# A change to a kernel

A Trainium2 kernel in Tile. Each change is traced through the code before it is run; then its result is given, and at the end why.

## The inputs

From the reference program:

~~~python
D_MODEL = 2048
BATCH = 1
SEQ = 512
DEPTH = 1
GRID_W = 64
HEAD_DIM = 128
N_Q_HEADS = 8
N_KV_HEADS = 2
Q_PER_KV = N_Q_HEADS // N_KV_HEADS
ATTN_W = N_Q_HEADS * HEAD_DIM
KV_W = N_KV_HEADS * HEAD_DIM
ROPE_THETA = 10000.0
Q_BLOCK = 128
HYENA_W = D_MODEL - ATTN_W
HYENA_GROUPS = 8
HYENA_ORDER = 2
SHORT_TAPS = 3
FILTER_EMB = 33
FILTER_HIDDEN = 64
DECAY_TARGET = 1e-2
FAST_DECAY_PCT = 0.3
SLOW_DECAY_PCT = 1.5
IN_W = (HYENA_ORDER + 1) * HYENA_W + ATTN_W + 2 * KV_W + 2 * D_MODEL
D_FF = -(-8 * D_MODEL // (3 * 256)) * 256
EPS = 1e-6
kernel_name = "hybrid_hyena_gqa_gated_encoder"
_drawn_inputs = setup_inputs
def setup_inputs(seed: int = 0) -> dict:
    key = jax.random.key(seed)
    ks = jax.random.split(key, 32)
    f32 = jnp.float32
    def dense(k, shape, fan_in):
        return jax.random.normal(k, (DEPTH,) + shape, f32) * (fan_in ** -0.5)
    def gain(k, n):
        return 1.0 + 0.05 * jax.random.normal(k, (DEPTH, n), f32)
    def small(k, shape):
        return 0.01 * jax.random.normal(k, (DEPTH,) + shape, f32)
    return {
        "x": jax.random.normal(ks[0], (BATCH, SEQ, D_MODEL), f32),
        "mix_norm_g": gain(ks[1], D_MODEL),
        "w_in": dense(ks[2], (D_MODEL, IN_W), D_MODEL),
        "b_gate": small(ks[3], (2 * D_MODEL,)),
        "hy_conv_w": dense(ks[4], (SHORT_TAPS, (HYENA_ORDER + 1) * HYENA_W), SHORT_TAPS),
        "hy_conv_b": small(ks[5], ((HYENA_ORDER + 1) * HYENA_W,)),
        "flt_w1": dense(ks[6], (FILTER_EMB, FILTER_HIDDEN), FILTER_EMB),
        "flt_b1": small(ks[7], (FILTER_HIDDEN,)),
        "flt_w2": dense(ks[8], (FILTER_HIDDEN, FILTER_HIDDEN), FILTER_HIDDEN),
        "flt_b2": small(ks[9], (FILTER_HIDDEN,)),
        "flt_w3": dense(ks[10], (FILTER_HIDDEN, FILTER_HIDDEN), FILTER_HIDDEN),
        "flt_b3": small(ks[11], (FILTER_HIDDEN,)),
        "flt_w4": dense(ks[12], (FILTER_HIDDEN, 2 * HYENA_W), FILTER_HIDDEN),
        "flt_freq": gain(ks[13], FILTER_HIDDEN),
        "hy_bias": jax.random.normal(ks[14], (DEPTH, HYENA_W), f32),
        "q_norm_g": gain(ks[15], HEAD_DIM),
        "k_norm_g": gain(ks[16], HEAD_DIM),
        "w_br_hyena": dense(ks[17], (HYENA_W, D_MODEL), HYENA_W),
        "w_br_attn": dense(ks[18], (ATTN_W, D_MODEL), ATTN_W),
        "w_out": dense(ks[19], (D_MODEL, D_MODEL), D_MODEL),
        "ffn_norm_g": gain(ks[20], D_MODEL),
        "w_ffn_gate": dense(ks[21], (D_MODEL, D_FF), D_MODEL),
        "w_ffn_up": dense(ks[22], (D_MODEL, D_FF), D_MODEL),
        "w_ffn_down": dense(ks[23], (D_FF, D_MODEL), D_FF),
    }
def setup_inputs(seed=0):
    import zlib
    import numpy as np
    out = dict(_drawn_inputs(seed))
    spreads = {}
    factors = {'b_gate': 22.102,
     'hy_conv_b': 6.436,
     'flt_b1': 8.0,
     'flt_b2': 8.0,
     'flt_b3': 8.0,
     'flt_freq': 8.0,
     'q_norm_g': 8.0,
     'k_norm_g': 8.0}
    for name, (base, spread) in spreads.items():
        noise = np.random.default_rng([zlib.crc32(name.encode()), seed]).standard_normal(out[name].shape)
        drawn = base * np.exp(spread * noise) if base else spread * noise
        out[name] = __import__('jax').numpy.asarray(drawn.astype(out[name].dtype))
    for name, factor in factors.items():
        out[name] = (out[name] * factor).astype(out[name].dtype)
    return out
~~~

## The kernel

This version passes the check below. Parts that the changes do not touch are left out, as marked.

~~~python
import math
from collections import deque
import numpy as np
import concourse.bass as bass
import concourse.tile as tile
from concourse import mybir
from concourse.masks import make_identity
F32 = mybir.dt.float32
F32R = mybir.dt.float32r
AF = mybir.ActivationFunctionType
ALU = mybir.AluOpType
AX = mybir.AxisListType
P = 128
S = 512
D = 2048
KT = D // P
HW = 1024
HT = HW // P
NQ = 4
NTB = S // P
FF = 5632
FT = FF // P
HD = 128
EPS = 1e-6
BLK = 8
GATES_AHEAD = 3
MLP_WAIT = 22
Z_WAIT0 = 16
N_WARM = 10
XW = 2
RS_STEP = 8
K_WAIT = 20
Q_WAIT = (25, 21)
S_WAIT0 = 6
S_WAIT = 2
V_WAIT = 1
T_WAIT = 1
DOWN = (12, 16, 16)
WIDE = 4
EARLY_ACTS = 4
NEARLY = 5
C_X0, C_X1, C_HV, C_Q, C_KV, C_GH, C_GA = 0, 1024, 2048, 3072, 4096, 4608, 6656
PC = {}
# ... lines 44 to 48 left out
NPC = _n
def weight_blocks():
    def cols(name, c0, nk, k0=0, w=P):
        return [(name, (k0 + k) * P, c0, w) for k in range(nk)]
    def gates(m):
        return cols("w_in", C_GH + m * P, KT) + cols("w_in", C_GA + m * P, KT)
# ... lines 55 to 61 left out
    for c0, m in ((C_KV, None), (C_Q, 0), (C_Q + 512, 1), (None, 2)):
        out += cols("w_in", c0, KT, w=512) if c0 is not None else []
        out += gates(m) if m is not None else []
    for m in range(KT):
        out += cols("w_br_hyena", m * P, HT) + cols("w_br_attn", m * P, HT)
    def quarters(name, c0, c1):
        for half, c in ((0, c0), (0, c1), (1, c1), (1, c0)):
            out.extend((name, k * P, c, P) for k in range(half, KT, 2))
    for m in range(GATES_AHEAD, KT):
        quarters("w_in", C_GH + m * P, C_GA + m * P)
    for k in range(KT):
        out += [("w_out", k * P, m * P, P) for m in range(WIDE)]
    for m in range(WIDE, KT):
        out += cols("w_out", m * P, KT)
    for j in range(0, FT, 2):
        for name in ("w_ffn_gate", "w_ffn_up"):
            quarters(name, j * P, (j + 1) * P)
    f0 = 0
    for n in DOWN:
        first = WIDE if f0 == 0 else 0
        for k in range(n if first else 0):
            out += [("w_ffn_down", (f0 + k) * P, m * P, P) for m in range(first)]
        for m in range(first, KT):
            out += cols("w_ffn_down", m * P, n, k0=f0)
        f0 += n
    return out
def layer_kernel(tc, wpk, xT, par, flt, zemb, w4, decT, tbl, tb2, rope, qkg, out):
    nc = tc.nc
    PSUM = bass.MemoryType.PSUM
    cpool = tc.alloc_tile_pool(name="cpool", bufs=1)
    dpool = tc.alloc_tile_pool(name="dpool", bufs=1, space=bass.MemoryType.DRAM)
    wpool = tc.alloc_tile_pool(name="wpool", bufs=1)
    tpool = tc.alloc_tile_pool(name="tpool", bufs=1)
    r1 = tc.alloc_tile_pool(name="r1", bufs=1)
    r3 = tc.alloc_tile_pool(name="r3", bufs=1)
    psm = tc.alloc_tile_pool(name="psm", bufs=1, space=PSUM)
    banks = {"pool": psm, "n": 8}
    def ps_tile(name):
        return banks["pool"].tile([P, S], F32, tag="ps", bufs=banks["n"], name=name)
    def mm(out, lhsT, rhs, start, stop, **kw):
        tc.keep_in_program_order(nc.tensor.matmul(out, lhsT=lhsT, rhs=rhs, start=start, stop=stop, **kw))
    def transpose(out, src):
        tc.keep_in_program_order(nc.tensor.transpose(out, src, ident))
    side = {"queue": deque(), "cur": None, "wait": 0, "n": 0}
    def step():
        side["n"] += 1
        if side["wait"] > 0:
            side["wait"] -= 1
            return
        if side["cur"] is None:
# ... lines 112 to 114 left out
        try:
            side["wait"] = (next(side["cur"]) or 1) - 1
        except StopIteration:
            side["cur"] = None
    def flush():
        while side["cur"] is not None or side["queue"]:
            side["wait"] = 0
            step()
    def queue(gen):
        side["queue"].append(gen)
    def tmp(name):
        return tpool.tile([P, S], F32, tag="tmp", bufs=5, name=name)
    state = {"tile": 0, "pos": BLK, "hi": None, "lo": None}
    def wblk(nb=1):
        st = state
        if st["pos"] >= BLK:
            i = st["tile"]
            raw = wpool.tile([P, BLK * P], F32, tag="raw", bufs=2, name=f"wr{i}")
            hi = wpool.tile([P, BLK * P], F32R, tag="whi", bufs=3, name=f"wh{i}")
            lo = wpool.tile([P, BLK * P], F32R, tag="wlo", bufs=3, name=f"wl{i}")
            st.update(tile=i + 1, pos=0, hi=hi, lo=lo, raw=raw)
        i, n = st["tile"] - 1, XW if st["tile"] <= 2 else BLK
        if st["pos"] % n == 0:
            c = slice(st["pos"] * P, (st["pos"] + n) * P)
            nc.sync.dma_start(st["raw"][:, c], wpk[i, :, c])
            nc.scalar.copy(st["hi"][:, c], st["raw"][:, c])
            nc.vector.tensor_tensor(st["lo"][:, c], st["raw"][:, c], st["hi"][:, c].bitcast(F32), ALU.subtract)
        a = st["pos"] * P
        st["pos"] += nb
        return st["hi"][:, a:a + nb * P], st["lo"][:, a:a + nb * P]
    def mm3(ps, ah, al, bh, bl, first, last, **kw):
        mm(ps, ah, bh, first, False, **kw)
        mm(ps, ah, bl, False, False, **kw)
        mm(ps, al, bh, False, last, **kw)
    def group(ps, act, k0=0, k1=None):
        n = len(act)
        for k in range(k0, n if k1 is None else k1):
            wh, wl = wblk()
            mm3(ps, wh, wl, act[k][0], act[k][1], k == 0, k == n - 1)
            step()
    def split(pool, src, th, tl, bh, bl, name):
        hi = pool.tile([P, S], F32R, tag=th, bufs=bh, name=name + "h")
        lo = pool.tile([P, S], F32R, tag=tl, bufs=bl, name=name + "l")
        nc.scalar.copy(hi, src)
        nc.vector.tensor_tensor(lo, src, hi.bitcast(F32), ALU.subtract)
        return hi, lo
    def rsqrt(pool, a, w, name):
        y = pool.tile([P, w], F32, tag=f"rs_y{w}", bufs=2, name=name + "y")
        t = pool.tile([P, w], F32, tag=f"rs_t{w}", bufs=2, name=name + "t")
        nc.scalar.activation(t, a, AF.Sqrt)
        nc.vector.reciprocal(y, t)
        nc.vector.tensor_tensor(t, y, y, ALU.mult)
        nc.vector.tensor_tensor(t, t, a, ALU.mult)
        nc.vector.tensor_scalar(t, t, -0.5, 1.5, ALU.mult, ALU.add)
        nc.vector.tensor_tensor(y, y, t, ALU.mult)
        return y
    prm = cpool.tile([P, NPC], F32, name="prm")
    nc.scalar.dma_start(prm, par)
    warm = cpool.tile([P, 1], F32, name="warm")
    nc.vector.memset(warm, 0.0)
    nc.scalar.copy(warm, warm)
    def pcol(name, i=0):
        a = PC[name] + i
        return prm[:, a:a + 1]
    ident = cpool.tile([P, P], F32, name="ident")
# ... lines 180 to 182 left out
    def token_rstd(acc, name, res):
# ... lines 184 to 186 left out
        a = cpool.tile([P, NTB], F32, tag="tr_a", bufs=1, name=name + "a")
        nc.vector.tensor_scalar(a, ss_ps[:, :NTB], 1.0 / D, EPS, ALU.mult, ALU.add)
        r = rsqrt(cpool, a, NTB, name + "r")
        ones = tpool.tile([P, P], F32, tag="ones", bufs=1, name=name + "ones")
# ... lines 191 to 200 left out
        res["r"] = r
    def sumsq_add(acc, src, k, name):
        if k == 0:
            nc.scalar.activation(acc, src, AF.Square)
        else:
            sq = tmp(f"{name}{k}")
            nc.scalar.activation(sq, src, AF.Square)
            nc.vector.tensor_tensor(acc, acc, sq, ALU.add)
    cv = tc.alloc_tile_pool(name="cv", bufs=1)
    def cw(name, shape, tag, bufs=1, dt=F32):
        return cv.tile(shape, dt, tag=tag, bufs=bufs, name=name)
    def work(name):
        return cw(name, [P, S], "wk", 6)
# ... lines 214 to 218 left out
    def fcol(name, i=0):
        c = {"cosb": 260, "sinb": 262, "nsinb": 264, "row0": 266}[name] + i
        return fl[:, c:c + 1]
# ... lines 222 to 224 left out
    MAGIC = 12582912.0
# ... lines 226 to 256 left out
    def w4_load(q):
        w4t[q] = tmp(f"w4r{q}")
        for h in range(2):
            nc.scalar.dma_start(w4t[q][h * 64:(h + 1) * 64], w4[q])
    def w4_parts(q):
        w4r = w4t[q]
        w4h = tpool.tile([P, S], F32R, tag="tmp", bufs=5, name=f"w4h{q}")
        w4s = cw(f"w4s{q}", [P, 512], "w4s", 1, F32R)
        nc.scalar.copy(w4h[64:], w4r[64:])
        nc.scalar.copy(w4s[:64], w4r[:64])
        nc.vector.tensor_tensor(w4s[64:], w4r[64:], w4h[64:].bitcast(F32), ALU.subtract)
        w4t[q] = w4s
    def filter_gen(q):
# ... lines 270 to 322 left out
        kd[q] = dpool.tile([S, S], F32, tag=f"kd{q}", bufs=1, name=f"kd{q}")
        for k in range(2):
# ... lines 325 to 334 left out
            E, O = tmp(f"ke{q}{k}"), tmp(f"ko{q}{k}")
# ... lines 336 to 341 left out
            for i, src in enumerate((E, O)):
                K = work(f"K{q}{k}{i}")
# ... lines 344 to 357 left out
    def conv_gen(q):
# ... lines 359 to 361 left out
        zl, zf_l, _ = zst[q]
# ... lines 363 to 371 left out
        def inverse(k):
            yhi, ylo = ys[k]
            for c in range(2):
                for h in range(2):
                    hsl = slice(h * 256, (h + 1) * 256)
                    csl = slice(h * 256 + c * P, h * 256 + (c + 1) * P)
                    o = ab[c][:, hsl]
                    mm(o, yhi[:, csl], Th[k][:, hsl], k == 0 and h == 0, False, skip_group_check=True)
                    mm(o, yhi[:, csl], Tl[k][:, hsl], False, False, skip_group_check=True)
                    mm(o, ylo[:, csl], Th[k][:, hsl], False, k == 3, skip_group_check=True)
        for k in range(4):
            ks = slice(k * P, (k + 1) * P)
            K = work(f"K{q}{k}")
# ... lines 385 to 421 left out
    for k in range(KT):
        xr = r3.tile([P, S], F32, tag="r", bufs=16, name=f"xr{k}")
        nc.sync.dma_start(xr, xT[k])
        hi = r1.tile([P, S], F32R, tag="hi", bufs=16, name=f"xh{k}")
        lo = r1.tile([P, S], F32R, tag="lo", bufs=16, name=f"xl{k}")
        nc.scalar.activation(hi, xr, AF.Copy, scale=pcol("mixg", k))
        nc.vector.scalar_tensor_tensor(lo, xr, pcol("mixg", k), hi.bitcast(F32), ALU.mult, ALU.subtract)
# ... lines 429 to 437 left out
    for j in range(4):
        for lst, i in ((Th, 0), (Tl, 1)):
            t = r3.tile([P, S], F32R, tag="r", bufs=16, name=f"T{i}{j}")
# ... lines 441 to 448 left out
    rbc = cpool.tile([P, S], F32, tag="bc", bufs=1, name="rbc")
# ... lines 450 to 456 left out
    for _ in gen:
        pass
    rstd = rs1["r"]
    def short_conv(ps, cidx, name, o):
        u = tmp(name + "u")
        nc.vector.tensor_tensor(u, ps, rbc, ALU.mult)
        nc.scalar.activation(o, u, AF.Identity, bias=pcol("cb", cidx), scale=pcol("cw", 24 + cidx))
        nc.vector.scalar_tensor_tensor(o[:, 1:], u[:, :S - 1], pcol("cw", cidx), o[:, 1:], ALU.mult, ALU.add)
        nc.vector.scalar_tensor_tensor(o[:, :S - 1], u[:, 1:], pcol("cw", 48 + cidx), o[:, :S - 1],
                                       ALU.mult, ALU.add)
        return o
    for q in range(NQ):
# ... lines 469 to 492 left out
        for c in range(2):
# ... lines 494 to 496 left out
            x0st[ct] = short_conv(p0, ct, f"x0{ct}", r3.tile([P, S], F32, tag="r", bufs=16, name=f"yh{ct}"))
    SCALE = HD ** -0.5
    def chunk(name):
        ps = [ps_tile(f"{name}{tb}") for tb in range(NTB)]
        for k in range(KT):
            wh, wl = wblk(4)
            for tb in range(NTB):
                tsl = slice(tb * P, (tb + 1) * P)
                xh, xl = xg[k][0][:, tsl], xg[k][1][:, tsl]
                mm(ps[tb], xh, wh, k == 0, False)
                mm(ps[tb], xh, wl, False, False)
                mm(ps[tb], xl, wh, False, k == KT - 1)
                step()
        return ps
# ... lines 511 to 513 left out
    at = tc.alloc_tile_pool(name="at", bufs=1)
    ats = tc.alloc_tile_pool(name="ats", bufs=1)
    def aw(name, shape, tag, bufs=1, dt=F32):
        return at.tile(shape, dt, tag=tag, bufs=bufs, name=name)
    rstd2 = ats.tile([P, NTB], F32, name="rstd2")
    nc.vector.tensor_tensor(rstd2, rstd, rstd, ALU.mult)
    nc.vector.tensor_scalar(rstd2, rstd2, 1.0 / HD, None, ALU.mult)
    def rope_tables(i, name):
        rp = aw("rp" + name, [P, 2, NTB, HD], "rp")
        gain = aw("gain" + name, [P, 2, HD], "gain")
        nc.scalar.dma_start(rp, rope)
        nc.scalar.dma_start(gain, qkg[i])
        for j in range(2):
            for tb in range(NTB):
                nc.gpsimd.tensor_tensor(rp[:, j, tb, :], rp[:, j, tb, :], gain[:, j, :], ALU.mult)
        return rp
    def norm_rope(ps, nh, rp, name):
        w = nh * HD
        ss = ats.tile([P, NTB, nh], F32, tag=f"nss{nh}", bufs=1, name=f"{name}ss")
# ... lines 533 to 561 left out
        return outs
    def head_T(src, h, th, tl, b, name):
        tp = ps_tile(name + "p")
        for tb in range(NTB):
            transpose(tp[:, tb * P:(tb + 1) * P], src[tb][:, h * HD:(h + 1) * HD])
        return split(at, tp, th, tl, b, b, name)
    kT, ya = [], []
    def k_gen(kr):
        yield K_WAIT
        for h in range(2):
            kT.append(head_T(kr, h, "kTh", "kTl", 2, f"kT{h}"))
            yield 2
    def attend_gen(g, qr):
# ... lines 575 to 580 left out
        last = None
        def scores(u):
# ... lines 583 to 585 left out
            for tb in (2 * pair, 2 * pair + 1):
# ... lines 587 to 590 left out
                sm = ats.tile([P, 4], F32, tag="sm", bufs=4, name="sm" + n)
# ... lines 592 to 601 left out
        def turn(u):
            pt[u] = []
            for s2 in range(2):
                tp = ps_tile(f"pt{g}{u}{s2}")
                for i, st in enumerate((2 * s2, 2 * s2 + 1)):
                    for b in range(2):
                        transpose(tp[:, (2 * i + b) * P:(2 * i + b + 1) * P], pr[u][b][:, st * P:(st + 1) * P])
                pt[u].append(split(at, tp, "pth", "ptl", 4, 4, f"pt{g}{u}{s2}s"))
        def values(u):
# ... lines 611 to 619 left out
            if pair == 1:
                y = r3.tile([P, S], F32, tag="r", bufs=16, name=f"ya{g}{h}")
# ... lines 622 to 643 left out
    gd = [[dpool.tile([P, S], F32, tag=f"gd{i}{m}", bufs=1, name=f"gd{i}{m}") for m in range(GATES_AHEAD)]
          for i in range(2)]
    def gate_pair(m):
        for i in range(2):
            gp = ps_tile(f"g{i}{m}")
            group(gp, xg)
            t = tmp(f"gt{i}{m}")
            nc.vector.tensor_tensor(t, gp, rbc, ALU.mult)
            nc.scalar.activation(t, t, AF.Sigmoid, bias=pcol("bgate", i * KT + m))
            nc.gpsimd.dma_start(gd[i][m], t)
# ... lines 654 to 658 left out
    H = 256
    NP = KT // 2
    SQ = 7 * H
    NRAW = 6
    ngain = cpool.tile([P, P], F32, name="ngain")
    for i, name in enumerate(("ffng", "mixg")):
        nc.vector.tensor_scalar(ngain[:, i * KT:(i + 1) * KT], prm[:, PC[name]:PC[name] + KT], -1.0, None, ALU.mult)
    bd = [[dpool.tile([P, S], F32, tag=f"bd{i}{m}", bufs=1, name=f"bd{i}{m}") for m in range(KT)] for i in range(2)]
    md = [dpool.tile([P, S], F32, tag=f"md{m}", bufs=1, name=f"md{m}") for m in range(KT)]
    x2d = [dpool.tile([P, S], F32, tag=f"x2d{m}", bufs=1, name=f"x2d{m}") for m in range(KT)]
    actd = [dpool.tile([P, S], F32, tag=f"actd{j}", bufs=1, name=f"actd{j}") for j in range(FT)]
    def seven(nm, gi):
        gain = ("ffng", "mixg")[gi]
        late, xs, raws = {}, [None] * NP, {"n": 0}
        def ev(name):
            return wq.tile([P, H], F32, tag="ev", bufs=6, name=nm + name)
        def x_sums(p, xe, xo):
            V = vp.tile([P, SQ], F32, tag="V", bufs=3, name=f"{nm}V{p}")
            b12 = ev(f"b12{p}")
            v = [V[:, i * H:(i + 1) * H] for i in range(7)]
            ge, go = pcol(gain, 2 * p), pcol(gain, 2 * p + 1)
            ngo = ngain[:, gi * KT + 2 * p + 1:gi * KT + 2 * p + 2]
            nc.scalar.activation(v[0], xe[:, :H], AF.Copy, scale=ge)
            nc.scalar.activation(b12, xe[:, H:], AF.Copy, scale=ge)
            nc.vector.tensor_tensor(v[2], b12, v[0], ALU.subtract)
            nc.scalar.activation(v[1], xo[:, :H], AF.Copy, scale=go)
            nc.scalar.activation(v[5], xo[:, H:], AF.Copy, scale=ngo)
            nc.vector.scalar_tensor_tensor(v[4], v[5], -1.0, b12, ALU.mult, ALU.subtract)
            nc.vector.scalar_tensor_tensor(v[3], v[4], -1.0, v[0], ALU.mult, ALU.subtract)
            nc.vector.scalar_tensor_tensor(v[6], v[3], -1.0, v[1], ALU.mult, ALU.subtract)
            return V
        def x_split(p, V, cuts):
            pool = xa if p < NEARLY else late["xb"]
            X = pool.tile([P, 2 * SQ], F32R, tag="X", bufs=NEARLY if p < NEARLY else NP - NEARLY, name=f"{nm}X{p}")
            X4 = X.rearrange("p (i h t) -> p i h t", i=7, h=2)
            V3 = V.rearrange("p (i t) -> p i t", i=7)
            for a, b in zip(cuts, cuts[1:]):
                nc.scalar.copy(X4[:, a:b, 0, :], V3[:, a:b])
                nc.vector.tensor_tensor(X4[:, a:b, 1, :], V3[:, a:b], X4[:, a:b, 0, :].bitcast(F32), ALU.subtract)
            xs[p] = X
        def raw_tile(i, name):
            n = raws["n"] % NRAW
            raws["n"] += 1
            if n < 2:
                t = wpool.tile([P, BLK * P], F32, tag="raw", bufs=2, name=name)
            elif n < NRAW - 1:
                t = wq.tile([P, BLK * P], F32, tag="rb", bufs=NRAW - 3, name=name)
            else:
                t = late["rc"].tile([P, BLK * P], F32, tag="rc", bufs=1, name=name)
            nc.sync.dma_start(t, wpk[i])
            return t
        def group_raws(n):
            t = {}
            for q, name in ((0, "a11"), (3, "a12"), (1, "a21"), (2, "a22")) if n == 0 else \
                    ((0, "a11"), (1, "a21"), (2, "a22"), (3, "a12")):
                t[name] = raw_tile(raws["base"] + 4 * n + q, f"{nm}{name}_{n}")
            return t
        def wsum(name, a, b):
            t = late["sg"].tile([P, BLK * P], F32, tag="sg", bufs=3, name=nm + name)
            nc.vector.tensor_tensor(t, a, b, ALU.add)
            return t
        def wsplit(w, name, pool=wpool, bufs=3):
            hi = pool.tile([P, BLK * P], F32R, tag="whi", bufs=bufs, name=f"{nm}wh{name}")
            lo = pool.tile([P, BLK * P], F32R, tag="wlo", bufs=bufs, name=f"{nm}wl{name}")
            nc.scalar.copy(hi, w)
            nc.vector.tensor_tensor(lo, w, hi.bitcast(F32), ALU.subtract)
            return hi, lo
        def product(bank, hl, i, first, p0=0, p1=NP):
            hi, lo = hl
            for p in range(p0, p1):
                x = xs[p][:, i * 2 * H:(i + 1) * 2 * H]
                mm(bank, hi[:, p * P:(p + 1) * P], x, first and p == 0, False, skip_group_check=True)
            for p in range(p0, p1):
                x = xs[p][:, i * 2 * H:(i * 2 + 1) * H]
                mm(bank[:, H:], lo[:, p * P:(p + 1) * P], x, False, p == NP - 1, skip_group_check=True)
        def fold(name, b):
            t = ev(name)
            nc.scalar.copy(t, b[:, :H])
            nc.vector.tensor_tensor(t, b[:, H:], t, ALU.add)
            return t
        def run(groups, rows, c_tiles, finish, sums=None, side_pool=None, norm=None, tail=None):
            raws["base"] = state["tile"]
            banks["pool"].release()
            psf = tc.alloc_tile_pool(name="psf" + nm, bufs=1, space=PSUM, reuse_waits="tile")
            banks.update(pool=psf, n=3)
            def bank(b, n):
                return psf.tile([P, S], F32, tag=b, bufs=2 if b == "x" else 1, name=f"{nm}{b}{n}")
            def pool(name, **kw):
                return tc.alloc_tile_pool(name=nm + name, bufs=1, reuse_waits="tile", **kw)
            for n in range(groups):
                w0 = group_raws(n)
                z, y, x = (bank(b, n) for b in "zyx")
                if tail and n == groups - 1:
                    next(tail)
                if n == 0:
                    h11 = wsplit(w0["a11"], "a11_0")
                    product(x, h11, 0, True, 0, NEARLY)
                    h12 = wsplit(w0["a12"], "a12_0")
                    product(z, h12, 1, True, 0, NEARLY)
                    for p in rows:
                        p.release()
# ... lines 760 to 794 left out
                c0, c1 = c_tiles(n, late["cp"])
# ... lines 796 to 799 left out
                nc.vector.tensor_tensor(c0[:, H:], v16, y[:, H:], ALU.subtract)
                s3 = wsum(f"s3_{n}", w0["a11"], w0["a21"])
                product(x, wsplit(s3, f"s3_{n}"), 4, False)
                nc.vector.tensor_tensor(v5, v5, x[:, :H], ALU.subtract)
                nc.vector.tensor_tensor(c1[:, H:], v5, x[:, H:], ALU.subtract)
                if n > 0:
                    product(z, wsplit(w0["a12"], f"a12_{n}"), 1, True)
                nc.vector.tensor_tensor(v1, z[:, :H], v1, ALU.add)
                nc.vector.tensor_tensor(c0[:, :H], z[:, H:], v1, ALU.add)
                product(x, wsplit(w0["a22"], f"a22_{n}"), 6, False)
                if norm and n == 0:
                    for _ in rs2:
                        pass
                if tail and n == groups - 1:
                    tail.send(late["sg"])
                d = ev(f"d_{n}")
                nc.scalar.activation(d, x[:, :H], AF.Copy, scale=-1.0)
                nc.vector.tensor_tensor(c1[:, :H], d, x[:, H:], ALU.subtract)
                finish(n, (c0, c1))
            state.update(tile=raws["base"] + 4 * groups, pos=BLK)
            for name in ("cp", "rc", "xb"):
                late[name].release()
            return late["sg"]
        V = {}
        return x_sums, x_split, V, run
    flush()
    ats.release()
# ... lines 827 to 830 left out
    pad = tc.alloc_tile_pool(name="pad", bufs=1, side="right", reuse_waits="tile")
    pad_t = pad.tile([P, 112], F32, name="pad_t")
    nc.vector.memset(pad_t, 0.0)
    wq = tc.alloc_tile_pool(name="wq", bufs=1, side="right", reuse_waits="tile")
    xa = tc.alloc_tile_pool(name="xa", bufs=1, side="right", reuse_waits="tile")
    vp = tc.alloc_tile_pool(name="vp", bufs=1, side="right", reuse_waits="tile")
    x_sums, x_split, V, run = seven("g", 1)
    def x_rows(k):
        t = tmp(f"xg{k}")
        nc.scalar.dma_start(t, xT[k])
        nc.vector.tensor_tensor(t, t, rbc, ALU.mult)
        return t
    for m in range(KT):
        gs = []
        for i, src in enumerate((yhs, yas)):
# ... lines 846 to 859 left out
        elif m >= GATES_AHEAD and m - GATES_AHEAD < NP:
            p = m - GATES_AHEAD
            V[p] = x_sums(p, x_rows(2 * p), x_rows(2 * p + 1))
            if p < NEARLY:
                x_split(p, V[p], (0, 7))
    def gate_finish(n, c):
        m = n + GATES_AHEAD
        for i, t in enumerate(c):
            nc.scalar.activation(t, t, AF.Sigmoid, bias=pcol("bgate", i * KT + m))
            b = tmp(f"br{i}{m}")
            nc.scalar.dma_start(b, bd[i][m])
            nc.vector.tensor_tensor(t, t, b, ALU.mult)
        nc.vector.tensor_tensor(c[0], c[0], c[1], ALU.add)
        nc.gpsimd.dma_start(md[m], c[0])
    def c_gates(n, cp):
        return [cp.tile([P, S], F32, tag="c", bufs=4, name=f"gc{i}_{n}") for i in range(2)]
    ms, mraw = [], []
    def m_load(m):
        mraw.append(tmp(f"mg{m}"))
        nc.scalar.dma_start(mraw[m], md[m])
    def m_split(m, pool, tag, bufs):
        hl = pool.tile([P, 2 * S], F32R, tag=tag, bufs=bufs, name=f"ms{m}")
        nc.scalar.copy(hl[:, :S], mraw[m])
        nc.vector.tensor_tensor(hl[:, S:], mraw[m], hl[:, :S].bitcast(F32), ALU.subtract)
        ms.append((hl[:, :S], hl[:, S:]))
    def m_first():
        for m in range(3):
            m_load(m)
        pool = yield
        for m in range(3):
            m_split(m, pool, "sg", 3)
        yield
    sgp = run(KT - GATES_AHEAD, [r1], c_gates, gate_finish, tail=m_first())
    banks["pool"].release()
    pso = tc.alloc_tile_pool(name="pso", bufs=1, space=PSUM, reuse_waits="tile")
    banks.update(pool=pso, n=8)
    r1 = tc.alloc_tile_pool(name="r1o", bufs=1, reuse_waits="tile")
    for m in range(3, KT):
        m_load(m)
        m_split(m, r1, "ms", KT - 3)
    vp = tc.alloc_tile_pool(name="vpf", bufs=1, side="right", reuse_waits="tile")
    x_sums, x_split, V, run = seven("f", 0)
    xt = []
    acc2 = None
    def o_rest(m, op):
        t = tmp(f"x2{m}")
        nc.scalar.dma_start(t, xT[m])
        nc.vector.tensor_tensor(t, op, t, ALU.add)
        nc.gpsimd.dma_start(x2d[m], t)
        xt.append(t)
        if m % 2:
            p = m // 2
            if p < NP - 1:
                V[p] = x_sums(p, xt[m - 1], xt[m])
            if p < NEARLY:
                x_split(p, V[p], (0, 7))
        if m < KT - 1:
            sumsq_add(acc2, t, m, "x2sq")
# ... lines 918 to 922 left out
    acc2 = tmp("acc2")
# ... lines 924 to 930 left out
    rbc2 = cpool.tile([P, S], F32, tag="bc", bufs=1, name="rbc2")
    acts, gated = {}, {}
    def act_tile(j, pool, bufs):
        t = pool.tile([P, 2 * S], F32R, tag="act", bufs=bufs, name=f"act{j}")
        acts[j] = (t[:, :S], t[:, S:])
        return acts[j]
    def act_split(j, src, pool, bufs):
        hi, lo = act_tile(j, pool, bufs)
        nc.scalar.copy(hi, src)
        nc.vector.tensor_tensor(lo, src, hi.bitcast(F32), ALU.subtract)
    def early_pool():
        nonlocal ea
        ea = tc.alloc_tile_pool(name="ea", bufs=1, side="right", reuse_waits="tile")
    def c_ffn(n, cp):
        return [tmp(f"c{i}_{n}") if n % 2 else cp.tile([P, S], F32, tag="c", bufs=4, name=f"c{i}_{n}")
                for i in range(2)]
    def swiglu(n, c):
        j, up = n // 2 * 2, n % 2
        if not up:
            for t in c:
                nc.vector.tensor_tensor(t, t, rbc2, ALU.mult)
                nc.scalar.activation(t, t, AF.Silu)
            gated[j] = c
            return
        for i, (t, g) in enumerate(zip(c, gated.pop(j))):
            nc.vector.tensor_tensor(t, t, g, ALU.mult)
            if j + i < EARLY_ACTS:
                act_split(j + i, t, ea, EARLY_ACTS)
            else:
                nc.gpsimd.dma_start(actd[j + i], t)
    ea = None
    sgp = run(FT, [r1, sgp], c_ffn, swiglu, sums=lambda: x_sums(NP - 1, xt[-2], xt[-1]), side_pool=early_pool,
        norm=lambda: sumsq_add(acc2, xt[-1], KT - 1, "x2sq"))
    sgp.release()
    banks["pool"].release()
    psd = tc.alloc_tile_pool(name="psd", bufs=1, space=PSUM, reuse_waits="tile")
    banks.update(pool=psd, n=8)
    r3 = tc.alloc_tile_pool(name="r3d", bufs=1, reuse_waits="tile")
    r1 = tc.alloc_tile_pool(name="r1d", bufs=1, reuse_waits="tile")
    NA = DOWN[0] - EARLY_ACTS
    def act_load(j, pool, bufs):
        t = tmp(f"actr{j}")
        nc.scalar.dma_start(t, actd[j])
        act_split(j, t, pool, bufs)
    dacc = [None] * KT
    def down(ci, f0, n, m, dp, done=False):
        last = ci == len(DOWN) - 1
        if ci == 0:
            dacc[m] = r3.tile([P, S], F32, tag="r", bufs=16, name=f"dacc{m}")
        if last:
            x2t = tmp(f"x2r{m}")
            nc.scalar.dma_start(x2t, x2d[m])
            nc.vector.tensor_tensor(dacc[m], dacc[m], rbc2, ALU.mult)
            nc.vector.tensor_tensor(dacc[m], dacc[m], x2t, ALU.add)
        if not done:
            group(dp, [acts[j] for j in range(f0, f0 + n)])
        if ci == 0:
            nc.scalar.copy(dacc[m], dp)
        elif not last:
            nc.vector.tensor_tensor(dacc[m], dacc[m], dp, ALU.add)
        else:
            t = tmp(f"dt{m}")
            nc.vector.tensor_tensor(t, dp, rbc2, ALU.mult)
            nc.vector.tensor_tensor(dacc[m], dacc[m], t, ALU.add)
            nc.sync.dma_start(out[m], dacc[m])
    f0 = 0
    for ci, n in enumerate(DOWN):
        if ci == 0:
            for j in range(EARLY_ACTS, n):
                act_load(j, r1, NA)
            dps = [ps_tile(f"d0{m}") for m in range(WIDE)]
            for k in range(n):
                for dp in dps:
                    wh, wl = wblk()
                    mm3(dp, wh, wl, acts[k][0], acts[k][1], k == 0, k == n - 1)
            for m in range(WIDE):
                down(ci, f0, n, m, dps[m], True)
        elif ci == 1:
            for p in (ea, xa, wq):
                p.release()
            r1e = tc.alloc_tile_pool(name="r1e", bufs=1, side="right", reuse_waits="tile")
            for j in range(f0, f0 + n):
                act_load(j, r1e, 24)
        else:
            for j in range(f0, f0 + n):
                act_load(j, r1e if j < f0 + 8 else r1, 24 if j < f0 + 8 else NA)
        for m in range(WIDE if ci == 0 else 0, KT):
            down(ci, f0, n, m, ps_tile(f"d{ci}{m}"))
        f0 += n
    for p in (r1e, pad, r1, r3, psd, tpool, wpool, dpool, cpool):
        p.release()
def _constants():
    f4 = np.float32
    i = np.arange(S)
    t64 = np.cos(np.pi * ((2 * i[:, None] + 1) * (2 * i[None, :] + 1) % 4096) / 2048.0).astype(f4)
    def two_part(t):
        u = t.view(np.uint32)
        hi = (((u.astype(np.uint64) + 0x7FF + ((u >> 12) & 1)) >> 12) << 12).astype(np.uint32).view(f4)
        return np.stack([hi, t - hi])
    tbl = two_part(t64).reshape(2, 4, P, S)
    m, j = i[:256], i[:256]
    arg = (2 * m[:, None] + 1) * j[None, :] % 1024
    sarg = (2 * m[:, None] + 1) * np.where(j == 0, 256, j)[None, :] % 1024
    cs = np.stack([np.cos(np.pi * arg / 512.0), np.sin(np.pi * sarg / 512.0)]).astype(f4)
    tb2 = two_part(cs).reshape(2, 2, 2, P, 256).transpose(0, 1, 3, 2, 4).reshape(2, 2, P, S)
    b = np.pi * (2 * m + 1) / 2048.0
    rot = [t.astype(f4).reshape(2, P).T for t in (np.cos(b), np.sin(b))]
    order = np.stack([2 * j, np.where(j == 0, 511, 2 * j - 1)]).reshape(2, 2, P).transpose(1, 0, 2).reshape(S)
    w = 2 * np.pi * (i + 0.5) / 1024.0
    cosw = np.cos(w / 2).astype(f4)[order].reshape(4, P).T
    sinw = (np.where(i % 2 == 0, 1.0, -1.0) * np.sin(w / 2)).astype(f4)[order].reshape(4, P).T
    pos = np.arange(S, dtype=f4)
    t = pos / f4(S - 1)
    fb = np.linspace(1e-4, 15, 16, dtype=f4)
    ang = (f4(2.0 * math.pi) * pos / f4(S))[:, None] * fb[None, :]
    zemb = np.concatenate([t[:, None], np.cos(ang), -np.sin(ang)], axis=-1).T
    lo_d, hi_d = math.log(1e-2) / 1.5, math.log(1e-2) / 0.3
    deltas = np.abs(np.linspace(lo_d, hi_d, HW, dtype=f4))
    dec = np.exp(-t[:, None] * deltas[None, :]).astype(f4)
    decT = dec.T.reshape(HT, P, S)
    inv = np.power(f4(10000.0), -np.arange(0, 64, 2, dtype=f4) / f4(64)).astype(f4)
    rope = np.zeros((P, 2, NTB, HD), f4)
    tok = np.arange(S)
    for half, pp in ((0, tok // 64), (1, tok % 64)):
        a = pp.astype(f4)[:, None] * inv[None, :]
        c, s = np.cos(a), np.sin(a)
        b = half * 64
        for j, v in enumerate((np.concatenate([c, c], 1), np.concatenate([-s, s], 1))):
            rope[:, j, :, b:b + 64] = v.reshape(NTB, P, 64).transpose(1, 0, 2)
    return tbl, tb2, rot, cosw, sinw, zemb, decT, rope
# ... lines 1061 to 1069 left out
    for name, r0, c0, w in blocks:
# ... lines 1071 to 1074 left out
    def put(name, v):
        par[:, PC[name]:PC[name] + v.shape[1]] = v
    def colmajor(v):
        return v.reshape(-1, P).T
# ... lines 1079 to 1103 left out
def kernel(**inputs):
    import concourse.bacc as bacc
    from concourse.bass_utils import run_bass_kernel_spmd
    arrays = _arrays(inputs)
    nc = bacc.Bacc("TRN2", target_bir_lowering=False, num_devices=1, dynamic_dma_scratch_size=4096)
    aps = {k: nc.dram_tensor(k, v.shape, F32, kind="ExternalInput").ap() for k, v in arrays.items()}
    out = nc.dram_tensor("out", (KT, P, S), F32, kind="ExternalOutput").ap()
    with tile.TileContext(nc) as tc:
        layer_kernel(tc, out=out, **aps)
    r = run_bass_kernel_spmd(nc, [arrays], core_ids=[0])
    got = np.asarray(r.results[0]["out"])
    return np.ascontiguousarray(got.reshape(D, S).T).reshape(1, S, D)
~~~

## The check

Each version is built for the chip and then run in the instruction-level simulator with its race detector on. The run must end, and the outputs must be finite and agree with the reference within bounds. A version can fail by a data race, a semaphore race, a deadlock, NaN or inf, wrong values, a read of memory that it has not written, or a refusal by the build. The simulator fills memory that was never written with NaN and refuses most reads of bytes that still belong to an earlier tile. Tile gives a tile its slot at its first write; tiles of one tag take their slots in the order in which the code first writes them, while other ready work may be reordered; a deadlock over slots is found when the kernel is built. The race detector takes semaphore waits and drains, with what follows from them, as order. Queue order serves between TensorE's matmuls and transposes, except in the row-tile case below; on another engine it does not order a compute instruction's write after an earlier compute instruction's read, whatever the distance. It also counts as data races, when nothing orders them, two engines on one PSUM bank and 32-partition quadrant, reads included; two matmuls from different row tiles of one tiling mode into one bank and quadrant; and two Pool instructions in which different Q7 cores both read or both write the same 16 partitions, the cores being counted from each operand's start partition. A wait on an engine's compute instruction covers its earlier compute instructions. Most reads of SBUF or PSUM bytes last written under another tensor's name are refused, padding included.

## Change 1, to the kernel above

~~~diff
--- before.py
+++ after.py
@@ -35,7 +35,7 @@
 S_WAIT = 2
 V_WAIT = 1
 T_WAIT = 1
-DOWN = (12, 16, 16)
+NSTD = 6
 WIDE = 4
 EARLY_ACTS = 4
 NEARLY = 5
@@ -64,9 +64,9 @@
         out += gates(m) if m is not None else []
     for m in range(KT):
         out += cols("w_br_hyena", m * P, HT) + cols("w_br_attn", m * P, HT)
-    def quarters(name, c0, c1):
+    def quarters(name, c0, c1, k0=0):
         for half, c in ((0, c0), (0, c1), (1, c1), (1, c0)):
-            out.extend((name, k * P, c, P) for k in range(half, KT, 2))
+            out.extend((name, (k0 + k) * P, c, P) for k in range(half, KT, 2))
     for m in range(GATES_AHEAD, KT):
         quarters("w_in", C_GH + m * P, C_GA + m * P)
     for k in range(KT):
@@ -76,14 +76,11 @@
     for j in range(0, FT, 2):
         for name in ("w_ffn_gate", "w_ffn_up"):
             quarters(name, j * P, (j + 1) * P)
-    f0 = 0
-    for n in DOWN:
-        first = WIDE if f0 == 0 else 0
-        for k in range(n if first else 0):
-            out += [("w_ffn_down", (f0 + k) * P, m * P, P) for m in range(first)]
-        for m in range(first, KT):
-            out += cols("w_ffn_down", m * P, n, k0=f0)
-        f0 += n
+    for f0 in (0, NSTD + KT):
+        for m in range(KT):
+            out += cols("w_ffn_down", m * P, NSTD, k0=f0)
+        for m in range(0, KT, 2):
+            quarters("w_ffn_down", m * P, (m + 1) * P, f0 + NSTD)
     return out
 def layer_kernel(tc, wpk, xT, par, flt, zemb, w4, decT, tbl, tb2, rope, qkg, out):
     nc = tc.nc
@@ -667,17 +664,19 @@
     md = [dpool.tile([P, S], F32, tag=f"md{m}", bufs=1, name=f"md{m}") for m in range(KT)]
     x2d = [dpool.tile([P, S], F32, tag=f"x2d{m}", bufs=1, name=f"x2d{m}") for m in range(KT)]
     actd = [dpool.tile([P, S], F32, tag=f"actd{j}", bufs=1, name=f"actd{j}") for j in range(FT)]
-    def seven(nm, gi):
-        gain = ("ffng", "mixg")[gi]
-        late, xs, raws = {}, [None] * NP, {"n": 0}
+    late = {}
+    def seven(nm, gi, nv=3):
+        xs, raws = [None] * NP, {"n": 0}
         def ev(name):
             return wq.tile([P, H], F32, tag="ev", bufs=6, name=nm + name)
         def x_sums(p, xe, xo):
-            V = vp.tile([P, SQ], F32, tag="V", bufs=3, name=f"{nm}V{p}")
+            V = vp.tile([P, SQ], F32, tag="V", bufs=nv, name=f"{nm}V{p}")
             b12 = ev(f"b12{p}")
             v = [V[:, i * H:(i + 1) * H] for i in range(7)]
-            ge, go = pcol(gain, 2 * p), pcol(gain, 2 * p + 1)
-            ngo = ngain[:, gi * KT + 2 * p + 1:gi * KT + 2 * p + 2]
+            ge, go, ngo = 1.0, 1.0, -1.0
+            if gi is not None:
+                ge, go = (pcol(("ffng", "mixg")[gi], 2 * p + i) for i in range(2))
+                ngo = ngain[:, gi * KT + 2 * p + 1:gi * KT + 2 * p + 2]
             nc.scalar.activation(v[0], xe[:, :H], AF.Copy, scale=ge)
             nc.scalar.activation(b12, xe[:, H:], AF.Copy, scale=ge)
             nc.vector.tensor_tensor(v[2], b12, v[0], ALU.subtract)
@@ -709,7 +708,7 @@
             return t
         def group_raws(n):
             t = {}
-            for q, name in ((0, "a11"), (3, "a12"), (1, "a21"), (2, "a22")) if n == 0 else \
+            for q, name in ((0, "a11"), (3, "a12"), (1, "a21"), (2, "a22")) if n == 0 and nm in "gf" else \
                     ((0, "a11"), (1, "a21"), (2, "a22"), (3, "a12")):
                 t[name] = raw_tile(raws["base"] + 4 * n + q, f"{nm}{name}_{n}")
             return t
@@ -736,21 +735,27 @@
             nc.scalar.copy(t, b[:, :H])
             nc.vector.tensor_tensor(t, b[:, H:], t, ALU.add)
             return t
-        def run(groups, rows, c_tiles, finish, sums=None, side_pool=None, norm=None, tail=None):
+        def run(groups, c_tiles, finish, rows=None, sums=None, side_pool=None, norm=None, tail=None, each=None):
             raws["base"] = state["tile"]
-            banks["pool"].release()
-            psf = tc.alloc_tile_pool(name="psf" + nm, bufs=1, space=PSUM, reuse_waits="tile")
-            banks.update(pool=psf, n=3)
+            if rows:
+                banks["pool"].release()
+                banks.update(pool=tc.alloc_tile_pool(name="psf" + nm, bufs=1, space=PSUM, reuse_waits="tile"), n=4)
             def bank(b, n):
-                return psf.tile([P, S], F32, tag=b, bufs=2 if b == "x" else 1, name=f"{nm}{b}{n}")
+                return banks["pool"].tile([P, S], F32, tag=b, bufs=2 if b == "x" else 1, name=f"{nm}{b}{n}")
             def pool(name, **kw):
                 return tc.alloc_tile_pool(name=nm + name, bufs=1, reuse_waits="tile", **kw)
+            if not rows:
+                late["rc"] = pool("rc")
+                late["cp"] = pool("cp")
             for n in range(groups):
+                first = rows and n == 0
+                if each:
+                    each(n)
                 w0 = group_raws(n)
                 z, y, x = (bank(b, n) for b in "zyx")
                 if tail and n == groups - 1:
                     next(tail)
-                if n == 0:
+                if first:
                     h11 = wsplit(w0["a11"], "a11_0")
                     product(x, h11, 0, True, 0, NEARLY)
                     h12 = wsplit(w0["a12"], "a12_0")
@@ -802,12 +807,13 @@
                 product(x, wsplit(s3, f"s3_{n}"), 4, False)
                 nc.vector.tensor_tensor(v5, v5, x[:, :H], ALU.subtract)
                 nc.vector.tensor_tensor(c1[:, H:], v5, x[:, H:], ALU.subtract)
-                if n > 0:
+                if not first:
                     product(z, wsplit(w0["a12"], f"a12_{n}"), 1, True)
                 nc.vector.tensor_tensor(v1, z[:, :H], v1, ALU.add)
                 nc.vector.tensor_tensor(c0[:, :H], z[:, H:], v1, ALU.add)
                 product(x, wsplit(w0["a22"], f"a22_{n}"), 6, False)
-                if norm and n == 0:
+                finish(n, 0, c0)
+                if norm and first:
                     for _ in rs2:
                         pass
                 if tail and n == groups - 1:
@@ -815,11 +821,10 @@
                 d = ev(f"d_{n}")
                 nc.scalar.activation(d, x[:, :H], AF.Copy, scale=-1.0)
                 nc.vector.tensor_tensor(c1[:, :H], d, x[:, H:], ALU.subtract)
-                finish(n, (c0, c1))
+                finish(n, 1, c1)
             state.update(tile=raws["base"] + 4 * groups, pos=BLK)
-            for name in ("cp", "rc", "xb"):
-                late[name].release()
-            return late["sg"]
+            late["cp"].release()
+            late["rc"].release()
         V = {}
         return x_sums, x_split, V, run
     flush()
@@ -862,15 +867,18 @@
             V[p] = x_sums(p, x_rows(2 * p), x_rows(2 * p + 1))
             if p < NEARLY:
                 x_split(p, V[p], (0, 7))
-    def gate_finish(n, c):
+    held = {}
+    def gate_finish(n, i, t):
         m = n + GATES_AHEAD
-        for i, t in enumerate(c):
-            nc.scalar.activation(t, t, AF.Sigmoid, bias=pcol("bgate", i * KT + m))
-            b = tmp(f"br{i}{m}")
-            nc.scalar.dma_start(b, bd[i][m])
-            nc.vector.tensor_tensor(t, t, b, ALU.mult)
-        nc.vector.tensor_tensor(c[0], c[0], c[1], ALU.add)
-        nc.gpsimd.dma_start(md[m], c[0])
+        nc.scalar.activation(t, t, AF.Sigmoid, bias=pcol("bgate", i * KT + m))
+        b = tmp(f"br{i}{m}")
+        nc.scalar.dma_start(b, bd[i][m])
+        nc.vector.tensor_tensor(t, t, b, ALU.mult)
+        if i:
+            nc.vector.tensor_tensor(t, held.pop(m), t, ALU.add)
+            nc.gpsimd.dma_start(md[m], t)
+        else:
+            held[m] = t
     def c_gates(n, cp):
         return [cp.tile([P, S], F32, tag="c", bufs=4, name=f"gc{i}_{n}") for i in range(2)]
     ms, mraw = [], []
@@ -889,7 +897,8 @@
         for m in range(3):
             m_split(m, pool, "sg", 3)
         yield
-    sgp = run(KT - GATES_AHEAD, [r1], c_gates, gate_finish, tail=m_first())
+    run(KT - GATES_AHEAD, c_gates, gate_finish, rows=[r1], tail=m_first())
+    late["xb"].release()
     banks["pool"].release()
     pso = tc.alloc_tile_pool(name="pso", bufs=1, space=PSUM, reuse_waits="tile")
     banks.update(pool=pso, n=8)
@@ -930,12 +939,12 @@
         o_rest(m, op)
     rbc2 = cpool.tile([P, S], F32, tag="bc", bufs=1, name="rbc2")
     acts, gated = {}, {}
-    def act_tile(j, pool, bufs):
-        t = pool.tile([P, 2 * S], F32R, tag="act", bufs=bufs, name=f"act{j}")
+    def act_tile(j, pool, tag, bufs):
+        t = pool.tile([P, 2 * S], F32R, tag=tag, bufs=bufs, name=f"act{j}")
         acts[j] = (t[:, :S], t[:, S:])
         return acts[j]
-    def act_split(j, src, pool, bufs):
-        hi, lo = act_tile(j, pool, bufs)
+    def act_split(j, src, pool, tag, bufs):
+        hi, lo = act_tile(j, pool, tag, bufs)
         nc.scalar.copy(hi, src)
         nc.vector.tensor_tensor(lo, src, hi.bitcast(F32), ALU.subtract)
     def early_pool():
@@ -944,80 +953,79 @@
     def c_ffn(n, cp):
         return [tmp(f"c{i}_{n}") if n % 2 else cp.tile([P, S], F32, tag="c", bufs=4, name=f"c{i}_{n}")
                 for i in range(2)]
-    def swiglu(n, c):
+    def swiglu(n, i, t):
         j, up = n // 2 * 2, n % 2
         if not up:
-            for t in c:
-                nc.vector.tensor_tensor(t, t, rbc2, ALU.mult)
-                nc.scalar.activation(t, t, AF.Silu)
-            gated[j] = c
+            nc.vector.tensor_tensor(t, t, rbc2, ALU.mult)
+            nc.scalar.activation(t, t, AF.Silu)
+            gated[j + i] = t
             return
-        for i, (t, g) in enumerate(zip(c, gated.pop(j))):
-            nc.vector.tensor_tensor(t, t, g, ALU.mult)
-            if j + i < EARLY_ACTS:
-                act_split(j + i, t, ea, EARLY_ACTS)
-            else:
-                nc.gpsimd.dma_start(actd[j + i], t)
-    ea = None
-    sgp = run(FT, [r1, sgp], c_ffn, swiglu, sums=lambda: x_sums(NP - 1, xt[-2], xt[-1]), side_pool=early_pool,
-        norm=lambda: sumsq_add(acc2, xt[-1], KT - 1, "x2sq"))
-    sgp.release()
-    banks["pool"].release()
-    psd = tc.alloc_tile_pool(name="psd", bufs=1, space=PSUM, reuse_waits="tile")
-    banks.update(pool=psd, n=8)
-    r3 = tc.alloc_tile_pool(name="r3d", bufs=1, reuse_waits="tile")
-    r1 = tc.alloc_tile_pool(name="r1d", bufs=1, reuse_waits="tile")
-    NA = DOWN[0] - EARLY_ACTS
-    def act_load(j, pool, bufs):
+        nc.vector.tensor_tensor(t, t, gated.pop(j + i), ALU.mult)
+        if j + i < EARLY_ACTS:
+            act_split(j + i, t, ea, "act", EARLY_ACTS)
+        else:
+            nc.gpsimd.dma_start(actd[j + i], t)
+    def act_raw(j):
         t = tmp(f"actr{j}")
         nc.scalar.dma_start(t, actd[j])
-        act_split(j, t, pool, bufs)
-    dacc = [None] * KT
-    def down(ci, f0, n, m, dp, done=False):
-        last = ci == len(DOWN) - 1
-        if ci == 0:
-            dacc[m] = r3.tile([P, S], F32, tag="r", bufs=16, name=f"dacc{m}")
-        if last:
-            x2t = tmp(f"x2r{m}")
-            nc.scalar.dma_start(x2t, x2d[m])
-            nc.vector.tensor_tensor(dacc[m], dacc[m], rbc2, ALU.mult)
-            nc.vector.tensor_tensor(dacc[m], dacc[m], x2t, ALU.add)
-        if not done:
-            group(dp, [acts[j] for j in range(f0, f0 + n)])
-        if ci == 0:
-            nc.scalar.copy(dacc[m], dp)
-        elif not last:
-            nc.vector.tensor_tensor(dacc[m], dacc[m], dp, ALU.add)
+        return t
+    def act_last(f0):
+        js = range(f0 + EARLY_ACTS, f0 + NSTD)
+        ts = [act_raw(j) for j in js]
+        pool = yield
+        for j, t in zip(js, ts):
+            act_split(j, t, pool, "sg", 3)
+        yield
+    ea = None
+    run(FT, c_ffn, swiglu, rows=[r1, late["sg"]], sums=lambda: x_sums(NP - 1, xt[-2], xt[-1]), side_pool=early_pool,
+        norm=lambda: sumsq_add(acc2, xt[-1], KT - 1, "x2sq"), tail=act_last(0))
+    def add_up(m, t):
+        nc.gpsimd.dma_start(x2d[m], t, accum_op=ALU.add)
+    def c_down(n, cp):
+        return [cp.tile([P, S], F32, tag="c", bufs=4, name=f"dc{i}_{n}_{state['tile']}") for i in range(2)]
+    def down_finish(n, i, t):
+        nc.vector.tensor_tensor(t, t, rbc2, ALU.mult)
+        add_up(2 * n + i, t)
+    def early_acts(n):
+        if 3 <= n < 3 + EARLY_ACTS:
+            j = NSTD + KT + n - 3
+            act_split(j, act_raw(j), ea, "act", EARLY_ACTS)
+    def out_finish(n, i, t):
+        m = 2 * n + i
+        nc.vector.tensor_tensor(t, t, rbc2, ALU.mult)
+        if n < NP - 1:
+            add_up(m, t)
+            if n > 0:
+                nc.gpsimd.dma_start(out[m - 2], x2d[m - 2])
+            return
+        nc.gpsimd.dma_start(out[m - 2], x2d[m - 2])
+        nc.vector.tensor_tensor(t, t, lasts[i], ALU.add)
+        nc.sync.dma_start(out[m], t)
+    lasts = []
+    def last_rows(n):
+        if n == NP - 1:
+            for m in (KT - 2, KT - 1):
+                lasts.append(tmp(f"xl{m}"))
+                nc.scalar.dma_start(lasts[-1], x2d[m])
+    for half, f0 in enumerate((0, NSTD + KT)):
+        vp = tc.alloc_tile_pool(name=f"vpd{half}", bufs=1, reuse_waits="tile")
+        x_sums, x_split, V, run = seven("de"[half], None, 2)
+        for m in range(KT):
+            dp = ps_tile(f"d{half}{m}")
+            group(dp, [acts[j] for j in range(f0, f0 + NSTD)])
+            t = tmp(f"dt{half}{m}")
+            nc.vector.tensor_tensor(t, dp, rbc2, ALU.mult)
+            add_up(m, t)
+            if m % 2 == 0:
+                j = f0 + NSTD + m
+                V[m // 2] = x_sums(m // 2, act_raw(j), act_raw(j + 1))
+                x_split(m // 2, V[m // 2], (0, 7))
+        vp.release()
+        if half == 0:
+            run(NP, c_down, down_finish, each=early_acts, tail=act_last(NSTD + KT))
         else:
-            t = tmp(f"dt{m}")
-            nc.vector.tensor_tensor(t, dp, rbc2, ALU.mult)
-            nc.vector.tensor_tensor(dacc[m], dacc[m], t, ALU.add)
-            nc.sync.dma_start(out[m], dacc[m])
-    f0 = 0
-    for ci, n in enumerate(DOWN):
-        if ci == 0:
-            for j in range(EARLY_ACTS, n):
-                act_load(j, r1, NA)
-            dps = [ps_tile(f"d0{m}") for m in range(WIDE)]
-            for k in range(n):
-                for dp in dps:
-                    wh, wl = wblk()
-                    mm3(dp, wh, wl, acts[k][0], acts[k][1], k == 0, k == n - 1)
-            for m in range(WIDE):
-                down(ci, f0, n, m, dps[m], True)
-        elif ci == 1:
-            for p in (ea, xa, wq):
-                p.release()
-            r1e = tc.alloc_tile_pool(name="r1e", bufs=1, side="right", reuse_waits="tile")
-            for j in range(f0, f0 + n):
-                act_load(j, r1e, 24)
-        else:
-            for j in range(f0, f0 + n):
-                act_load(j, r1e if j < f0 + 8 else r1, 24 if j < f0 + 8 else NA)
-        for m in range(WIDE if ci == 0 else 0, KT):
-            down(ci, f0, n, m, ps_tile(f"d{ci}{m}"))
-        f0 += n
-    for p in (r1e, pad, r1, r3, psd, tpool, wpool, dpool, cpool):
+            run(NP, c_down, out_finish, each=last_rows)
+    for p in (ea, xa, wq, pad, late["xb"], late["sg"], banks["pool"], tpool, wpool, dpool, cpool):
         p.release()
 def _constants():
     f4 = np.float32
~~~

### Trace

**1. The hunks in order.**
- `DOWN` goes and `NSTD = 6` comes.
- `weight_blocks`: `quarters` gains `k0`, and the down weights become two halves of six plain rows plus sixteen quartered rows.
- `seven`: `late` is shared, V gets `nv` buffers, gains are optional, and the raw order depends on `nm`.
- `run`: `ps` becomes 4 banks, pools are made when there are no `rows`, `n == 0` becomes `first`, and `finish` is called once per c tile.
- `gate_finish` and `swiglu` take one tile, with `held` and `gated` between calls.
- The down phase uses accumulating DMAs into `x2d`, tag `sg` for two acts, `ea` for four, and `vpd` pools.
- The final release list is new.

**2. Weight order.** For f0 = 0, 16 × 6 = 96 blocks make 12 tiles of `BLK` 8. `quarters` then gives 8 pairs × 4 × 8 blocks, 32 tiles, with rows 6..21. For f0 = 22 the plain rows are 22..27 and the quartered ones 28..43. All 44 row blocks are covered once. The kernel runs `group` for 16 m, which ends on a full tile, and then `run(NP, ...)` takes `raws["base"] = state["tile"]`. It closes with `tile=base + 4*groups, pos=BLK`. Quarter 0 is a11, 1 is a21, 2 is a22 and 3 is a12, as `group_raws` maps them. The indices agree.

**3. PSUM.** z, y and two x banks plus `n=4` make 8 banks, 16 KiB per partition. `if rows:` releases the old pool first. The d and e runs keep the f pool and its tags. It fits.

**4. Pool stacks.** After the f run, cp and rc are released, while sg and xb stay on the left. `vpd0` goes on top and is released before `rc` and `cp` are made. The right side holds pad, wq, xa and ea. The final order `ea, xa, wq, pad`, then `xb, sg`, then `tpool, wpool`, is last in, first out. The lines of `run` that make these pools and release vp are left out.

**5. SBUF in the down phase.**
- Left: wpool 8 × 4096 = 32768; tpool 5 × 2048 + 512 = 10752; sg 3 × 4096 = 12288; xb 3 × 14336 = 43008; vpd 2 × 7168 = 14336.
- Right: pad 448; wq 6 × 1024 + 3 × 4096 = 18432; xa 5 × 14336 = 71680; ea 4 × 4096 = 16384.
- The sum is 220096. The limit is about 229376 − 4096 = 225280, which leaves about 5,000 for cpool.
- cpool holds ident 512, ngain 512, bc 2048, prm and small tiles. `NPC` is left out; about 184 columns would be 736 bytes, and the whole near 4000. It appears to fit by about 1 KiB. The growth over the later groups of the f run, with rc and cp made, is 14336 − 12288 = 2048.

**6. Do the acts survive to their reads?** In the last f group, `next(tail)` loads actd[4] and actd[5], stored by group 5. `tail.send(late["sg"])` comes after the last `wsum`, so two of the three sg slots stay with acts 4 and 5 through the 16 plain groups. In the d run, `early_acts` at n = 3..6 fills 22..25 into ea, and `act_last(22)` fills 26 and 27. The old acts have no readers left. The tag `sg` has 4096 bytes either way.

**7. Can tag `tmp` (5 slots) deadlock?**
- Last f group: actr4, actr5 and c0 and c1 of group 43 are four.
- Last gate group: mg0..2 and br0 are four before the split frees the first three.
- Plain loop: one dt plus two actr.
- e run, last group: two xl tiles.

None exceeds five.

**8. Accumulating DMAs.** `nc.gpsimd.dma_start(x2d[m], t, accum_op=ALU.add)` is issued from GpSimd, the engine to which the Trainium skill's DMA page ties accumulation. That page warns that an accumulate beside another access of the same bytes loses a write unless the earlier semaphore is waited for. Each x2d[m] is one named DRAM tile, so the tile dependencies put waits between the store, the three adds and the read. Trips of `out_finish`: n = 1 copies rows 0 and 1, n = 6 copies 10 and 11, and n = 7 copies 12 and 13. Rows 14 and 15 are t plus `lasts`, read after the half-1 plain add. The queue alone is not relied on, and each row is written to `out` once.

**9. Arithmetic of the down sums.** Each part is multiplied by `rbc2` before it is added, which equals the old `dacc * rbc2`. With `gi=None` the scales are 1.0, 1.0 and −1.0, giving the same seven sums without gain. X slots: p 0..4 in xa and 5..7 in xb, three buffers. V with two buffers is split directly after it is made.

**10. Moved calls in the first f group.** The old tail was `product(x, ... a22 ...)`, then `if norm and n == 0: for _ in rs2: pass`, then c1, then `finish(n, (c0, c1))`. The new one is:

`finish(n, 0, c0)`
`if norm and first: for _ in rs2: pass`

Who reads what in `finish(0, 0, c0)`? `swiglu` with n = 0 takes `if not up:` and issues `nc.vector.tensor_tensor(t, t, rbc2, ALU.mult)` at once.

Who writes `rbc2`? It is made by `rbc2 = cpool.tile([P, S], F32, tag="bc", bufs=1, ...)` before the run, with no printed write. The loop over `rs2` has body `pass`, and nothing after it fills `rbc2`. So the write is inside the `rs2` generator, which the last row's `norm` sum must precede. Lines 191 to 200 of `token_rstd` and the part of `run` that may advance `rs2` are left out.

**11. Can the write be earlier?** It could, if the left-out lines of `run` advance `rs2` past the broadcast and leave only `res["r"] = r`. In the old order the drain stood just in front of the first reader of `rbc2`, which is where the last piece of the norm, the broadcast, was due. If that piece is still pending, the multiply on c0 is traced before any write of `rbc2`. A dependency tracker cannot make it wait for a write traced later. Tag `bc` has one slot, whose bytes last belonged to `rbc` or have no owner under the name `rbc2`. The read then falls on another tile's bytes. c1 is finished after the drain and is unaffected.

**12. The same move in the gate run.** `gate_finish` reads `rbc` nowhere, only bd and the gate bias. `held.pop(m)` follows the i = 0 call. This is sound.

**13. Weighing.** The down phase, banks, slots and DRAM order close on printed lines, except the cpool sum, which is close. The one exposed access is `rbc2` in the first `swiglu` call, now in front of the drain of `rs2`. It is fixed by program order, so it would occur on every schedule if the broadcast is still pending there. The forecast is a refused read of `rbc2` before its write, with doubt left by the unseen advances of `rs2`.

Verdict before the run: it reads memory that it has not written, or goes out of bounds (chance of passing: 35 in 100).

### Result

The version read memory that it had not written, or went out of bounds.

~~~text
RuntimeError: Attempt to read data for sbuf tensor rbc2_11049 (id: 1698) accessed memory that's potentially conflicting with
  - rbc_439 (line 446, 
~~~

## Trying a fix

Steps 10, 11 and 13 found it: the refused tensor `rbc2_11049` is read by `swiglu` inside `finish(0, 0, c0)`, while its one-slot tag `bc` still holds `rbc_439`. The message is cut after line 446. The drain of `rs2` has to be traced before that call.

~~~diff
--- before.py
+++ after.py
@@ -813,8 +813,8 @@
                 nc.vector.tensor_tensor(c0[:, :H], z[:, H:], v1, ALU.add)
                 product(x, wsplit(w0["a22"], f"a22_{n}"), 6, False)
-                finish(n, 0, c0)
                 if norm and first:
                     for _ in rs2:
                         pass
+                finish(n, 0, c0)
                 if tail and n == groups - 1:
                     tail.send(late["sg"])
~~~

The drain again precedes every reader of `rbc2`, as before the change, and c0 is still finished ahead of c1. No tile, slot or bank is added, and the failing version had already been built. What remains is a fault hidden behind the early stop: the accumulating DMAs into `x2d`, the `sg` and `ea` reuse, or a wrong sum in the down phase. Their printed lines agree, so a pass is likely. Chance of passing: 85 in 100.

The patched version passed the check.

The pass confirms the order. That the drain of `rs2` holds the write of `rbc2` rested on left-out lines, and the run bears it out. The patched version was not run on a chip. The patch cures the fault and gives up only the early c0 call of group 0 in the f run, where `norm and first` holds. Every group, this one included, still finishes c0 ahead of c1. No other printed place shows the slip.

## Why change 1 failed

The check refuses most reads of bytes last written under another tensor's name, and Tile's dependency tracking ties a read only to a write traced before it. The starting kernel called `finish(n, (c0, c1))` after the drain, which protected the multiply. A chip would be harmed too (not run): c0 of group 0 would take the old `rbc` factors.

The trace in hindsight. Steps 10 and 11 decided it, and they hold.

Step 8 is false in "the three adds". Rows 0 to 13 of `x2d` get four: the plain add and the quartered add of each half. Only rows 14 and 15 get three, their last part being added through `lasts`.

Step 11 left open whether the broadcast was still pending, as lines of `token_rstd` and `run` are left out. The results settle that it was.

Step 5 estimated `NPC`. The pass of the patched version, with the same pools, settles that the space suffices in the build. It also settles for the check the `tmp` slots of step 7 and the DRAM order of step 8.

To carry over. When one callback is split in two and a half moves earlier, list every tile that half reads and check that its writer, including a generator drained nearby, is still traced before it.
